# A change to a kernel

A Trainium2 kernel in Tile. Each change is traced through the code before it is run; then its result is given, and at the end why.

## The inputs

From the reference program:

~~~python
D_MODEL = 1024
BATCH = 1
SEQ = 256
DEPTH = 4
CTX_LEN = 256
GRID_W = 64
N_MIXERS = 3
CHUNK = 128
N_RET = (DEPTH + 2) // 3
N_MLSTM = (DEPTH + 1) // 3
N_RWKV = DEPTH // 3
RET_HEADS = 4
RET_DK = D_MODEL // RET_HEADS
RET_QK = RET_HEADS * RET_DK
RET_V = 2 * D_MODEL
RET_DV = RET_V // RET_HEADS
RET_IN = 2 * RET_QK + 2 * RET_V
ROPE_BASE = 10000.0
MLSTM_INNER = 2 * D_MODEL
MLSTM_HEADS = 4
MLSTM_DH = MLSTM_INNER // MLSTM_HEADS
QKV_BLOCK = 4
N_QKV_BLOCKS = MLSTM_INNER // QKV_BLOCK
MLSTM_CONV = 3
RWKV_N = 64
RWKV_HEADS = D_MODEL // RWKV_N
RWKV_DECAY_LORA = 64
RWKV_A_LORA = 64
DEEPNORM_ALPHA = (2.0 * DEPTH) ** 0.25
DEEPNORM_BETA = (8.0 * DEPTH) ** -0.25
LN_EPS = 1e-5
HEAD_NORM_EPS = 1e-6
RWKV_GN_EPS = 64e-5
kernel_name = "hybrid_retnet_mlstm_rwkv7_deepnorm_dit"
~~~

The reference program's inputs, by name, type and shape:

~~~text
x: float32 [1, 256, 1024]
c: float32 [1, 1024]
ctx: float32 [1, 256, 1024]
c_ctx: float32 [1024]
ada_w: float32 [4, 1024, 3072]
ada_b: float32 [4, 3072]
ln_g: float32 [4, 1024]
ln_b: float32 [4, 1024]
ret_w_in: float32 [2, 1024, 6144]
ret_decay: float32 [2, 2, 4]
ret_w_out: float32 [2, 2048, 1024]
ml_w_in: float32 [1, 1024, 4096]
ml_conv_w: float32 [1, 3, 2048]
ml_conv_b: float32 [1, 2048]
ml_w_qkv: float32 [1, 3, 512, 4, 4]
ml_gate_w: float32 [1, 2, 6144, 8]
ml_gate_b: float32 [1, 2, 8]
ml_skip: float32 [1, 2048]
ml_gn_g: float32 [1, 2048]
ml_w_out: float32 [1, 2048, 1024]
rk_mix: float32 [1, 6, 1024]
rk_w_rkvg: float32 [1, 4, 1024, 1024]
rk_w0: float32 [1, 2, 1024]
rk_w1: float32 [1, 2, 1024, 64]
rk_w2: float32 [1, 2, 64, 1024]
rk_a0: float32 [1, 2, 1024]
rk_a1: float32 [1, 2, 1024, 64]
rk_a2: float32 [1, 2, 64, 1024]
rk_k_k: float32 [1, 1024]
rk_k_a: float32 [1, 1024]
rk_r_k: float32 [1, 16, 64]
rk_gn_g: float32 [1, 1024]
rk_gn_b: float32 [1, 1024]
rk_w_out: float32 [1, 1024, 1024]
~~~

## The kernel

This version passes the check below. Parts that the changes do not touch are left out, as marked.

~~~python
from contextlib import ExitStack
import numpy as np
import concourse.bass as bass
import concourse.tile as tile
from concourse import mybir
F32 = mybir.dt.float32
F32R = mybir.dt.float32r
PSUM = bass.MemoryType.PSUM
DRAM = bass.MemoryType.DRAM
ACT = mybir.ActivationFunctionType
OP = mybir.AluOpType
D = 1024
KT = D // 128
T = 512
HALF = 256
ALPHA = (2.0 * 4) ** 0.25
LN_EPS = 1e-5
HEAD_EPS = 1e-6
GN_EPS = 64e-5
CTX, LAT = 0, 1
QSLOTS = dict(q=6, lnsq=2, lnt=2)
FILL = (1, 1, 0, 1, 1, 1, 0)
MSEQ = "Z0 Z2 F0 S0 X Z4 Z3 Z1 Z5 Z7 V0 R0 Z6 A F1 A W0 S1 V1 O0 F2 R1 W1 O1 A S2 V2 A R2 A F3 W2 S3 V3 R3 A W3 O2"
STN, FPM = 12, 2
LNV = (0, 1, 4)
S1, S2, GSTEP = 1, 2, 4
CS, AKN, GN, WN, RBN, KBN = 8, 8, 4, 4, 5, 2
ENG = (0, 0, 1, 1, 1, 0, 0, 0)
EARLY, FIN = 0, 3
TPW = 2, 4, 4
UPS = ()
ORDER = "P0 P1 G0 G1 G2 G3 H0 H1 H2 H3 I0 J0 A0 T0-1 T1-1 T2-1 T3-1"
CS2 = {"th": 2}
RET_SLOTS = dict(v=(8, "vh vl qh sg"), z=(5, "zl"), colb=(1, "colb"), m=(3, "mself mtmp"), p=(1, "p32"), s=(29, ""), lnpart=(1, "lnpart"))
ADA3 = 0, 0, 0, 0, 0, 0, 1, 6
REST = 12, 3, 0, 0
ML_SLOTS = dict(x=(8, "xc"), sd=(7, "sd sq gq gc"), s=(5, ""), w=(5, "xmr W rd dm"), wqk=(2, "wqkh lss ngm"), v=(9, "vh vl xcs szt xm gwt"), wv=(1, "wv"))
M1_SLOTS = dict(z=(12, "zh zl ng"), m=(4, "szr wqkl"), xm=(3, "acc cv Wl colb lnpart rxm"))
def f(ap):
    return ap.bitcast(F32)
class Norm:
# ... lines 42 to 68 left out
        for n, src in enumerate((x, q)):
            nc.tensor.matmul(self.sums[32 * j:32 * j + 32, n * HALF:n * HALF + HALF], net.ones[:, 0:32], src,
                             start=c < 4 and n == 0, stop=c >= 4 and n == 1, tile_position=(0, 32 * j))
    def stats(self):
        net, nc, i, st = self.net, self.net.nc, self.i, self.st
        col = net.pq.tile([128, 6], F32, tag="lncol", bufs=2, name="lncol")
        dm, v, rs = col[:, 0:2], col[:, 4:6], col[:, 2:4]
        part, pc = net.t("lnpart"), net.pt("ps", 4)
        nc.scalar.activation(part, self.sums, ACT.Copy, scale=1.0 / 32)
# ... lines 78 to 83 left out
        ps = net.rows(col[:, 0:4], T)
# ... lines 85 to 106 left out
    def late(self):
        nc = self.net.nc
        for k in range(KT):
            x = self.x[k]
            nc.gpsimd.tensor_tensor(out=x, in0=x, in1=self.rs, op=OP.mult)
            nc.gpsimd.tensor_scalar(out=x, in0=x, scalar1=self.cs[:, 2, k:k + 1], scalar2=self.cs[:, 3, k:k + 1], op0=OP.mult, op1=OP.add)
class Net:
    def __init__(self, es, tc, a, out, nlayers=4):
# ... lines 115 to 125 left out
        c = lambda name, *shape: self.const.tile([128, *shape], F32, name=name)
# ... lines 127 to 142 left out
        self.X = [self.px.tile([128, T], F32, tag=f"x{k}", name=f"x{k}") for k in range(KT)]
# ... lines 144 to 146 left out
    def rsqrt(self, out, x):
        self.nc.gpsimd.tensor_tensor(out=out, in0=x, in1=self.nhalf[:, 0:x.shape[-1]], op=OP.pow)
    def pool(self, es, name, bufs, **kw):
        return es.enter_context(self.tc.tile_pool(name=name, bufs=bufs, **kw))
    def filler(self, n=0):
        if self.fill and FILL[n]:
            self.ada(*self.fill.pop(0))
    def run_late(self):
        for ln in self.late:
            ln.late()
        self.late = []
    def open_pw(self, name, bufs=(3, 4, 4), side="right"):
        self.pw_bufs = bufs
        self.pw_es = ExitStack()
        self.pw = self.pool(self.pw_es, "pw" + name, 3, side=side)
    def open_po(self, name):
        self.po_es = ExitStack()
        self.po = self.pool(self.po_es, "po" + name, 4, space=PSUM)
    def open_slots(self, es, name, groups, side="left"):
        pool = self.pool(es, name, 1, side=side)
        self.groups.update({n: (pool, tag, bufs) for tag, (bufs, names) in groups.items() for n in names.split() + [""] * (tag == "s")})
    def t(self, name, dt=F32, n=512):
        pool, tag, bufs = self.groups.get(name) or self.groups[""]
        t = pool.tile([128, 512], dt, tag=tag, bufs=bufs, name=name)
        return t if n == 512 else t[:, 0:n]
    def q(self, name, n=HALF):
        tag = name if name in QSLOTS else "q"
        t = self.pq.tile([128, HALF], F32, tag=tag, bufs=QSLOTS[tag], name=name)
        return t if n == HALF else t[:, 0:n]
    def new_h(self, i=0):
        if i == 2:
            self.h32 = self.ph.tile([128, KT, 512], F32, tag="A", name="h32")
            return
        self.hA = self.ph.tile([128, KT, 512], F32R, tag="A", name="hA")
        self.hB = self.ph.tile([128, KT, 512], F32R, tag="B", name="hB")
        self.hH = [self.hA[:, k] for k in range(KT)]
        self.hL = [self.hB[:, k] for k in range(KT)]
    def pt(self, tag, n=512):
        pool = self.po if tag == "po" else self.psum
        t = pool.tile([128, 512], F32, tag=tag, name=tag)
        return t if n == 512 else t[:, 0:n]
    def raw(self, src, n):
        t = self.pw.tile([128, 1024], F32, tag="wraw", bufs=self.pw_bufs[0], name="wraw")
        self.nc.sync.dma_start(t.rearrange("p (k n) -> p k n", n=n), src)
        return t
    def split(self, t, n):
        nc = self.nc
        h = self.pw.tile([128, 1024], F32R, tag="wh", bufs=self.pw_bufs[1], name="wh")
        l = self.pw.tile([128, 1024], F32R, tag="wl", bufs=self.pw_bufs[2], name="wl")
        nc.scalar.activation(h, t, ACT.Copy)
        self.nsplit += 1
        (nc.gpsimd if self.nsplit % 4 in self.psplit else nc.vector).tensor_tensor(out=l, in0=t, in1=f(h), op=OP.subtract)
        r = lambda x: x.rearrange("p (k n) -> p k n", n=n)
        return r(h), r(l)
    def unit(self, w, n0, n=256, lo=0, hi=None):
        src = w[:, n0:n0 + n].rearrange("(k p) n -> p k n", p=128)
        out = []
        g = 1024 // n
        for k0 in range(lo, hi or src.shape[1], g):
            h, l = self.split(self.raw(src[:, k0:k0 + g], n), n)
            out += [(h[:, k], l[:, k]) for k in range(g)]
        return out
    def mm3(self, ps, lhs, rhs, start=True, stop=True):
        mm = self.nc.tensor.matmul
        mm(ps, lhs[0], rhs[0], start=start, stop=False)
        mm(ps, lhs[0], rhs[1], start=False, stop=False)
        mm(ps, lhs[1], rhs[0], start=False, stop=stop)
    def proj(self, w, c, lo, hi):
        ps = self.pt("pp", hi - lo)
        s = slice(c * 128, c * 128 + 128)
        for k in range(KT):
            self.mm3(ps, (w[k][0][:, s], w[k][1][:, s]), (self.hH[k][:, lo:hi], self.hL[k][:, lo:hi]), k == 0, k == KT - 1)
        return ps
    def first_proj(self, jobs, by_k=False, po=4):
        out = [self.pt("po" if n < po else "pp", T - lo) for n, (_, _, lo) in enumerate(jobs)]
        if by_k:
# ... lines 223 to 234 left out
        return out
    def halves(self, src, h, l, eng=None):
        self.nc.scalar.activation(h, src, ACT.Copy)
        (eng or self.nc.vector).tensor_tensor(out=l, in0=src, in1=f(h), op=OP.subtract)
        return h, l
    def ada(self, i, pieces, nb=4, slots=None):
        nc = self.nc
        if i not in self.mods:
            self.mods[i] = self.const.tile([128, 24, 2], F32, name=f"mod{i}")
        mod = self.mods[i]
        w = self.a["ada_w"]
        raw, cols, bank, small = slots or (self.raw, 1024, lambda: self.pt("ps"), lambda: self.q("adatr"))
# ... lines 247 to 261 left out
    def shift(self, i, k, st):
        return self.mods[i][:, k, st:st + 1]
    def scale1(self, i, k, st):
        return self.mods[i][:, 8 + k, st:st + 1]
    def gate(self, i, k, st):
        return self.mods[i][:, 16 + k, st:st + 1]
    def make_h(self, i, k, st, src, s, b):
        nc = self.nc
        sl = slice(st * HALF, st * HALF + HALF)
        out = self.h32[:, k, sl] if i == 2 else self.q("hfull")
        nc.vector.tensor_scalar(out=out, in0=src, scalar1=s, scalar2=b, op0=OP.mult, op1=OP.add)
        if i != 2:
            h, l = self.hH[k][:, sl], self.hL[k][:, sl]
            nc.scalar.activation(h, out, ACT.Copy)
            (nc.gpsimd if k % 2 else nc.vector).tensor_tensor(out=l, in0=out, in1=f(h), op=OP.subtract)
    def start(self):
        nc = self.nc
        units = self.first = [[], []]
        with ExitStack() as es:
            ps = self.pool(es, "st", 1, side="right")
            def raw(src, n):
                t = ps.tile([128, 1024], F32, tag="raw", bufs=STN, name="raw")
                nc.sync.dma_start(t.rearrange("p (k n) -> p k n", n=n), src)
                return t
# ... lines 286 to 298 left out
    def add_out(self, i, c, st, ps):
        sl = slice(st * HALF, st * HALF + HALF)
        x = self.X[c][:, sl]
        self.nc.vector.scalar_tensor_tensor(out=x, in0=ps, scalar=self.gate(i, c, st), in1=x, op0=OP.mult, op1=OP.add)
# ... lines 303 to 355 left out
    def columns(self, ps, parts):
        for n, (t, x) in enumerate(parts):
            self.nc.tensor.matmul(ps[:, t:t + 1], x, self.ones[:, 0:1], start=n == 0, stop=n == len(parts) - 1)
    def rows(self, col, n, tag="ps"):
        b = self.t("colb", n=n)
        self.nc.vector.tensor_copy(b.rearrange("p (t m) -> p t m", m=128), col.unsqueeze(2).broadcast_to([128, n // 128, 128]))
        ps = self.pt(tag, n)
        for t in range(n // 128):
            self.nc.tensor.matmul(ps[:, t * 128:t * 128 + 128], b[:, t * 128:t * 128 + 128], self.ident, start=True, stop=True)
        return ps
    def rsqrt_rows(self, squares, n, scale, eps, tag="ps"):
        nc = self.nc
        m = n // 128
        col = self.pq.tile([128, 4], F32, tag="col", bufs=2, name="col")[:, 0:m]
        pc = self.pt(tag, m)
        self.columns(pc, [(t, x[:, t * 128:t * 128 + 128]) for x in squares for t in range(m)])
        nc.scalar.activation(col, pc, ACT.Identity, scale=scale, bias=eps)
        self.rsqrt(col, col)
        return self.rows(col, n, tag)
    def retention(self, i, j):
# ... lines 376 to 378 left out
        with ExitStack() as es:
            cst = self.pool(es, f"rc{i}", 1)
            c = lambda name, *shape: cst.tile([128, *shape], F32, name=name)
# ... lines 382 to 399 left out
            def first(h):
                qk, v = self.ret_qk(h, *args), []
                self.ret_v(h, v, 0, w_in)
                return qk, v
# ... lines 404 to 450 left out
    def ret_v(self, h, v, u, w_in):
        w = self.unit(w_in, 2048 + 512 * h + 256 * u)
        o = slice(u * 256, u * 256 + 256)
        for tt in range(4):
            if u == 0:
                v.append((self.t("vh", F32R), self.t("vl", F32R)))
            ps = self.pt("pp", 256)
            s = slice(tt * 128, tt * 128 + 128)
            for k in range(KT):
                self.mm3(ps, (self.hH[k][:, s], self.hL[k][:, s]), w[k], k == 0, k == KT - 1)
            self.halves(ps, v[tt][0][:, o], v[tt][1][:, o])
    def ret_values(self, h, qk, v, w_in, w_out, streams, rope, w384, lg, lgx):
# ... lines 463 to 466 left out
        P = []
# ... lines 468 to 514 left out
    def mlstm(self, i, j):
        nc, a = self.nc, self.a
        w_in, w_out = a["ml_w_in"][j], a["ml_w_out"][j]
        with ExitStack() as es:
# ... lines 519 to 523 left out
            c = lambda name, *shape: cst.tile(list(shape), F32, name=name)
# ... lines 525 to 533 left out
            def gate_weights(g):
                ps = self.pt("ps")
                for k in range(4):
                    kt = 4 * g + k
                    wt = [t[:, k * 128:k * 128 + 128] for t in gwt[g]]
                    s, s2 = slice(k * 32, k * 32 + 32), slice(128 + k * 32, 160 + k * 32)
                    nc.tensor.matmul(ps[:, s], wt[0], gq[0][:, kt], start=True, stop=False)
                    nc.tensor.matmul(ps[:, s], wt[1], gq[1][:, kt], start=False, stop=True)
                    nc.tensor.matmul(ps[:, s2], wt[2], gq[2][:, kt], start=True, stop=True)
                for n, t in ((0, gcx), (1, gcv)):
                    nc.scalar.activation(t[:, 4 * g:4 * g + 4], ps[:, n * 128:n * 128 + 128].rearrange("p (k n) -> p k n", n=32), ACT.Copy)
            def gate_load(g):
                gwt[g] = [self.t("gwt") for _ in range(3)]
                for x in range(3):
                    nc.sync.dma_start(gwt[g][x].rearrange("p (k n) -> p k n", n=128), a["ml_wT"][x][:, 4 * g:4 * g + 4])
            xcd = self.dram.tile([8, 128, T], F32, name="xcd")
            xm, xc, gwt = [], [], {}
            xmd = self.dram.tile([16, 128, T], F32, name="xmd")
# ... lines 552 to 588 left out
            sz = [self.dram.tile([128, T], F32, name=f"sz{k}") for k in range(16)]
            xd = [self.dram.tile([128, T], F32, name=f"xe{k}") for k in range(KT)]
# ... lines 591 to 594 left out
            def Z(u):
                nonlocal cols
                w = self.unit(w_in, 2048 + u * 256)
                for cc in range(2):
                    ps = self.proj(w, cc, 0, T)
                    t = self.t("szt")
                    nc.scalar.activation(t, ps, ACT.Silu)
                    nc.sync.dma_start(sz[2 * u + cc], t)
                for _ in range(GSTEP):
                    cols = next(gates, None) or cols
            def F(h):
                nonlocal cols
                for cols in gates:
                    pass
                if h >= 2:
                    for c in range(4):
                        xc[4 * h + c] = self.t("xc")
                        nc.sync.dma_start(xc[4 * h + c], xcd[4 * h + c - 8])
                st["f", h] = self.ml_front(h, xc, cols[0], masks)
            def S(h):
                st["s", h] = self.ml_scores(h, st["f", h], *cols[1:])
            def V(h):
                st["v", h] = self.ml_v(h, xmd)
            def R(h):
                st["r", h] = self.ml_rd(st["s", h][1])
            def W(h):
                st["z", h] = self.ml_values(h, st["s", h][0], st["r", h], st["v", h], gng, sz, xc, skip)
            def O(h):
                self.out_rows(i, w_out, 512 * h, st["z", h], 0, (CTX, LAT))
            def X(_):
                self.X = [self.px.tile([128, T], F32, tag=f"x{k}", name=f"x{k}") for k in range(KT)]
                for k in range(KT):
                    nc.sync.dma_start(self.X[k], xd[k])
            def A(_):
                self.filler()
# ... lines 630 to 633 left out
    def ml_gates(self, gps, sel, gb, cst):
# ... lines 635 to 646 left out
        B, G = r("B"), r("G")
        def scan(out, x, op, other):
            nc.vector.tensor_tensor_scan(out=out[0:32], data0=other[0:32], data1=x[0:32], initial=0.0, op0=op[0], op1=op[1])
            yield
            init = 0.0
            for s in (slice(0, HALF), slice(HALF, T)):
                rv = lambda t: t[32:64, s][:, ::-1]
                nc.vector.tensor_tensor_scan(out=rv(out), data0=rv(other), data1=rv(x), initial=init, op0=op[0], op1=op[1])
                init = out[32:64, s.start:s.start + 1]
            yield
# ... lines 657 to 660 left out
        nc.scalar.activation(B, B, ACT.Exp, scale=-1.0)
        nc.vector.tensor_scalar(out=G, in0=G, scalar1=-1.0, scalar2=None, op0=OP.mult)
        dg = self.dram.tile([64, T], F32, name="dg")
        nc.sync.dma_start(dg, G)
        cols = []
        for t, nm in ((ig, "gcol"), (B, "ecol")):
            col = cst.tile([128, 4, 64], F32, name=nm)
# ... lines 668 to 673 left out
    def ml_front(self, h, xc, dg, masks):
# ... lines 675 to 681 left out
        ps = self.pt("ps")
# ... lines 683 to 686 left out
        if h:
            hA = self.ph.tile([128, KT, 512], F32R, tag="A", name="mA")
            hB = self.ph.tile([128, KT, 512], F32R, tag="B", name="mB")
            xt, ut = ([(t[:, c], t[:, 4 + c]) for c in range(4)] for t in (hA, hB))
        else:
            xt = [(self.t("zh", F32R), self.t("zl", F32R)) for c in range(4)]
            ut = [[self.px.tile([128, T], F32R, tag=f"x{2 * c + n}", name="mu") for n in range(2)] for c in range(4)]
# ... lines 694 to 714 left out
    def ml_scores(self, h, parts, gcol, ecol):
        nc = self.nc
        x, u, ng, ngm = parts
        SD = {}
        for jt in range(4):
# ... lines 720 to 734 left out
            for d in range(2):
                dm = self.t("dm", n=n)
                bias = gcol[:, jt, 32 * d + h:32 * d + h + 1]
                for sl, src in [(diag, ngm[d])] + [(p, ng[d]) for p in pieces[d]]:
                    nc.scalar.activation(dm[:, sl.start - lo:sl.stop - lo], src[:, sl], ACT.Exp, bias=bias)
                sd = self.t("sd") if jt < 2 else both[:, d * HALF:d * HALF + HALF]
                for sl in self.spans(jt, d):
                    o = slice(sl.start - lo, sl.stop - lo)
                    nc.vector.scalar_tensor_tensor(out=sd[:, o], in0=ps[:, o], scalar=512.0 ** -0.5, in1=dm[:, o], op0=OP.mult, op1=OP.mult)
                SD[jt, d] = sd
        pc = self.pt("ps", 8)
        add = lambda o, x, y: nc.gpsimd.tensor_tensor(out=o, in0=x, in1=y, op=OP.add)
        parts = []
# ... lines 748 to 757 left out
        den = self.pq.tile([128, 8], F32, tag="den", bufs=2, name="den")
# ... lines 759 to 764 left out
    def ml_rd(self, den):
        out = []
        for d in range(2):
            r = self.t("rd")
            self.nc.scalar.activation(r, self.rows(den[:, 4 * d:4 * d + 4], T), ACT.Copy)
            out.append(r)
        return out
    def ml_v(self, h, xmd):
# ... lines 773 to 776 left out
        for jt in range(4):
            ps = self.pt("ps")
            xm = self.t("xmr").rearrange("p (k n) -> p k n", n=128)
            nc.sync.dma_start(xm, xmd[k0:k0 + 4, :, jt * 128:jt * 128 + 128].rearrange("k p n -> p k n"))
            for c in range(4):
                s = slice(c * 128, c * 128 + 128)
                nc.tensor.matmul(ps[:, s], xm[:, c], wv[:, s], start=True, stop=True)
            vh, vl = self.t("vh", F32R), self.t("vl", F32R)
            nm = self.pq.tile([128, 1], F32, tag="nm", bufs=4, name="nm")
# ... lines 786 to 791 left out
    def ml_values(self, h, SD, rd, v, gng, sz, xc, skip):
# ... lines 793 to 795 left out
        for c in range(4):
            t = self.t("szr")
            nc.sync.dma_start(t, sz[k0 + c])
            szr.append(t)
        po = [self.pt("po") for _ in range(4)]
        for jt in range(4):
            vh, vl = v[jt]
            lo = 0 if jt < 2 else HALF
            n = T - lo
            W = self.t("W", n=n)
# ... lines 806 to 837 left out
    def spans(jt, d):
        if jt < 2:
            return [slice(jt * 128, T)] if d == 0 else [slice(0, T)] if jt else [slice(0, 128), slice(HALF, T)]
        return [slice(jt * 128, T)] if d == 0 else [slice(HALF, jt * 128 + 128)]
    def rwkv(self, i, j):
        nc, a = self.nc, self.a
        mm = nc.tensor.matmul
        with ExitStack() as es:
            prk = self.pool(es, "rk", 1)
            c = lambda name, *shape: prk.tile([128, *shape], F32, name=name)
            K = {}
# ... lines 849 to 854 left out
            def load(names):
                for nm, _ in names:
                    nc.sync.dma_start(K[nm], a["rk_" + nm])
            def load_rest():
                load(consts[4:])
                nc.vector.tensor_scalar(out=K["ka2"], in0=K["ka"], scalar1=-1.0, scalar2=2.0, op0=OP.mult, op1=OP.add)
                for nm in ("w0", "a0", "rk"):
                    nc.vector.tensor_scalar(out=K[nm], in0=K[nm], scalar1=0.5, scalar2=None, op0=OP.mult)
# ... lines 863 to 868 left out
            B = {nm: self.dram.tile([8, 128, T], F32, name="m" + nm) for nm in ("k", "kk", "r", "g", "z")}
            B["V"] = self.dram.tile([T, D], F32, name="mV")
            xd = [self.dram.tile([128, T], F32, name=f"xd{p}") for p in range(8)]
# ... lines 872 to 887 left out
            with ExitStack() as eo:
                self.groups = {}
                self.open_slots(eo, "ro", dict(s=(10, "")), side="right")
                z = [(self.t("zh", F32R), self.t("zl", F32R)) for _ in range(4)]
                for p, pair in enumerate(z):
                    self.halves(zc[p], *[x[:, 0:HALF] for x in pair], nc.gpsimd)
                    for j, t in last.items():
# ... lines 895 to 898 left out
    def rk_pair(self, tag):
        return [self.t(tag, F32R) for _ in range(2)]
    def rk_project(self, K, B, p1, p0, load_rest):
        nc, a = self.nc, self.a
        mm = nc.tensor.matmul
        cs = lambda name: p0.tile([128, 4, 128], F32, tag="cs", bufs=CS, name=name).rearrange("p q t -> p (q t)")
        h = self.h32
        xx = self.ph.tile([128, KT, 512], F32, tag="B", name="xx")
# ... lines 907 to 934 left out
        def mixed(m, k, sl=slice(0, T)):
            t = self.t("rxm")[:, sl]
            nc.vector.scalar_tensor_tensor(out=t, in0=xx[:, k, sl], scalar=K["mix"][:, m, k:k + 1], in1=h[:, k, sl], op0=OP.mult, op1=OP.add)
            return t
        def mix_split(m, sl=slice(0, T)):
            if sl.start == 0:
                hs = [self.rk_pair("szr") for _ in range(2)]
                for pool, tag, n in ((p0, "AD0", 1024), (p1, "W0", 1536), (p1, "W1", 1536)):
                    t = pool.tile([128, n], F32R, tag=tag, bufs=1, name="xk")
                    hs.append((t[:, 0:512], t[:, 512:1024]))
                hs += [self.rk_pair("zh") for _ in range(3)]
                self.hH, self.hL = zip(*hs)
            for k in range(KT):
                self.halves(mixed(m, k, sl), self.hH[k][:, sl], self.hL[k][:, sl])
        def lora(sl):
            for ps, (m, out, fn), w in zip(lps, loras, lw):
                for k in range(KT):
                    mm(ps[:, sl], w[:, k], mixed(m, k, sl), start=k == 0, stop=k == KT - 1)
                nc.scalar.activation(out[:, sl], ps[:, sl], fn)
        w = a["rk_w_rkvg"]
        loras = (1, K["tw"], ACT.Tanh), (4, K["ta"], ACT.Copy)
        lw = [p0.tile([128, KT, 128], F32, tag=tag, bufs=1, name="lw") for tag in ("LS", "O2")]
# ... lines 957 to 963 left out
        first = self.first_proj([(x, cc, 0) for x in wu for cc in range(2)])
        lps = [self.pt("ps") for _ in loras]
        lora(slice(0, T))
        for u in range(0, 4, 2):
            kk, nps = [], self.pt("ps")
            for p in range(2 * u, 2 * u + 4):
                if u and p % 2 == 0:
                    wk = self.unit(w[1], p * 128)
                ps = self.proj(wk, p % 2, 0, T) if u else first[p]
                t, t2 = cs("kt"), p1.tile([128, 768], F32, tag="AK", bufs=4, name="kkt")[:, 0:512]
# ... lines 974 to 979 left out
                j = 32 * (p % 4)
                mm(nps[j:j + 32], K["hs32"], s, start=True, stop=True, tile_position=(0, j))
            rn = cs("rn")
            nc.scalar.activation(rn, nps, ACT.Sqrt)
            nc.vector.tensor_scalar(out=rn, in0=rn, scalar1=1e-12, scalar2=None, op0=OP.max)
            nc.vector.reciprocal(rn, rn)
            for p in range(2 * u, 2 * u + 4):
                ps = self.pt("ps")
                j = 32 * (p % 4)
                mm(ps, K["hb32"][j:j + 32], rn[j:j + 32], start=True, stop=True, tile_position=(j, 0))
                t = kk[p % 4]
                nc.vector.tensor_tensor(out=t, in0=t, in1=ps, op=OP.mult)
                nc.sync.dma_start(B["kk"][p], t)
        return h, xx
    def rk_rest(self, K, B, xd, h, xx, few, pairs):
# ... lines 995 to 997 left out
        def mix(m):
            hs = []
            for k in range(KT):
                t = self.t("rxm")
                nc.vector.scalar_tensor_tensor(out=t, in0=xx[:, k], scalar=K["mix"][:, m, k:k + 1], in1=h[:, k], op0=OP.mult, op1=OP.add)
                hs.append(self.halves(t, *pairs[m](k)))
            return hs
        def keep(fn, ps, dst):
            for c in range(0, ps.shape[-1], 256):
                ev[0] += 1
                t = few[ev[0] % len(few)]
                nc.scalar.activation(t, ps[:, c:c + 256], fn)
                nc.sync.dma_start(dst[:, c:c + 256], t)
        def by_feature(hs, w, fn, dst):
            for u in range(4):
                wu = self.unit(w, u * 256)
                for cc in range(2):
                    ps = self.pt("pp")
                    s = slice(cc * 128, cc * 128 + 128)
                    for k in range(KT):
                        self.mm3(ps, (wu[k][0][:, s], wu[k][1][:, s]), hs[k], k == 0, k == KT - 1)
                    keep(fn, ps, dst[2 * u + cc])
                    yield
# ... lines 1021 to 1028 left out
        for u in range(4):
            wu = self.unit(w[2], u * 256)
            for tt in range(4):
                ps = self.pt("pp", 256)
                s = slice(tt * 128, tt * 128 + 128)
                for k in range(KT):
# ... lines 1035 to 1040 left out
    def rk_core(self, es, e0, K, B, xd, h, xx, p1, p0):
        nc = self.nc
        mm = nc.tensor.matmul
        pg = self.pool(es, "g2", 1, space=PSUM)
        pool = {}
        tl = lambda tag, n, *shape: pool.get(tag, p1).tile([128, *shape], F32, tag=tag, bufs=n, name=tag)
        def slot(name):
            p, tag, n = pool.get(name) or (p0, "cs", CS)
            return p.tile([128, 4, 128], F32, tag=tag, bufs=n, name=name)
        fin = lambda name: pool["fin"].tile([128, 4, 128], F32, tag="fin", bufs=FIN, name=name)
        bank = lambda tag: self.pt(tag).rearrange("p (q t) -> p q t", q=4)
        two = lambda: pg.tile([128, 4, 256], F32, tag="g2", bufs=2, name="g2")
        copy = lambda o, x: nc.scalar.activation(o, x, ACT.Copy)
        vcopy = lambda o, x: nc.vector.tensor_copy(o, x)
        cat = lambda t: t.rearrange("p h t -> p (h t)")
        class Ring:
            def __init__(self, tiles, init=lambda t: None):
                self.t, self.n, self.init = [], 0, init
                self.more(tiles)
            def more(self, tiles):
                self.t += tiles
                for t in tiles:
                    self.init(t)
            def next(self):
                self.n += 1
                return self.t[(self.n - 1) % len(self.t)]
        zero = lambda t: (nc.gpsimd if ENG[4] else nc.vector).memset(t, 0.0)
        own = lambda p, name, ms, *shape: [p.tile([128, *shape], F32, name=f"{name}{m}") for m in ms]
        few = [self.q(nm) for nm, n in QSLOTS.items() for _ in range(n)]
        f32r = lambda p, tag, n, cols: p.tile([128, cols], F32R, tag=tag, bufs=n, name=tag)
        def spare(k):
            if k < 2:
                return [f32r(p1, "AK", 4, 768)[:, 0:512] for _ in range(2)]
            if k < 5:
                t = f32r(p0, ("AD0", "LS", "O2")[k - 2], 1, 1024)
                return t[:, 0:512], t[:, 512:1024]
            if k < 7:
                return [self.px.tile([128, 512], F32R, tag=f"x{2 * k - 6 + n}", name="xv") for n in range(2)]
            return self.rk_pair("zh")
# ... lines 1080 to 1083 left out
        pa = self.ph.tile([128, 4, 2, 4, 2, 64], F32, tag="A", name="bdA")
        pb = self.ph.tile([128, 8, 4, 2, 64], F32, tag="B", name="bdB")
        rb, rk = Ring([pa[:, m] for m in (0, 1)], zero), Ring([pa[:, m] for m in (2, 3)][:KBN], zero)
        rV, rR = [Ring([pb[:, m] for m in ms], zero) for ms in ((0, 1), (2, 3))]
        M = pb[:, 4:8].rearrange("p u q h t -> p (u q) h t")
        zero(M)
        roff = Ring([t[:, k:k + 128].rearrange("p (q t) -> p q t", q=4) for t in few[:4] for k in (0, 128)])
        rLo = Ring([t.rearrange("p (t b) -> p t b", b=8) for t in few[4:8]])
        rW = Ring([p1.tile([128, 4, 2, 192], F32, tag=f"W{m}", bufs=1, name=f"W{m}") for m in range(2)], lambda t: nc.gpsimd.tensor_copy(
            t[:, :, :, 128:192], K["II"].unsqueeze(1).unsqueeze(1).broadcast_to([128, 4, 2, 64])))
        rRB = Ring([self.px.tile([128, 4, 128], F32, tag=f"x{m}", name=f"RB{m}") for m in range(4)])
        rL = Ring(own(p0, "eL", range(2), 4, 2, 65), lambda t: nc.vector.memset(t[:, :, :, 0:1], 1.0))
        block = lambda tag: p0.tile([128, 32, 32], F32, tag=tag, bufs=1, name=tag)
        rA = Ring([block("AD0")], zero)
        rAK = Ring([p1.tile([128, 4, 192], F32, tag="AK", bufs=4, name="AK") for _ in range(4)])
        S = {}
        Y, bon = {}, {}
        hrk = p1.tile([128, 8, 32], F32, name="hrk")
        for p in range(8):
            nc.vector.tensor_scalar(out=hrk[:, p], in0=K["hs32"], scalar1=K["rk"][:, p:p + 1], scalar2=None, op0=OP.mult)
        c0 = -0.5 * float(np.exp(-0.5))
        E_L, E_B, E_K, E_Y, E_V = [nc.gpsimd if x else nc.vector for x in ENG[:3] + ENG[6:8]]
        qcopy = copy if ENG[5] & 1 else vcopy
        gcopy = copy if ENG[5] & 2 else vcopy
        if ENG[3]:
            vcopy = copy
        chunk = lambda d, s: s if d == 0 else (3 - s if s < 4 else 11 - s)
        def prep(d, s0, hf):
            lo = 64 * min(chunk(d, s0), chunk(d, s0 + 1))
            tok, P = slice(lo, lo + 128), slice(4 * hf, 4 * hf + 4)
            tile_ = lo // 128
            st = lambda t: t.rearrange("p q (s t) -> p q s t", s=2)
            rev = (lambda t: t) if d == 0 else (lambda t: t[:, :, ::-1])
            def load(nm):
                t = slot(nm)
                nc.sync.dma_start(t, B[nm][P, :, tok].rearrange("q p t -> p q t"))
                return t
            kk, k, r_ = load("kk"), load("k"), load("r")
            z = two().rearrange("p (x q) (y t) -> p x (q y) t", x=2, y=2)
            for p in range(4):
                gp = 4 * hf + p
                for x, (w, tt) in enumerate((("w2", "tw"), ("a2", "ta"))):
                    r = slice(64 * (d ^ x), 64 * (d ^ x) + 64)
                    mm(z[:, x, p], K[w][r, gp * 128:gp * 128 + 128], K[tt][r, tok], start=True, stop=True, tile_position=(r.start, 0))
            em, th = slot("em"), slot("th")
            L = em
# ... lines 1130 to 1143 left out
            nc.vector.scalar_tensor_tensor(out=kk, in0=th, scalar=1.0, in1=kk, op0=OP.add, op1=OP.mult)
            bb, kb = rb.next(), rk.next()
            for h in range(2):
                r = slice(64 * h, 64 * h + 64)
                E_B.tensor_tensor(out=bb[r, :, :, h].rearrange("p s q t -> p q s t"), in0=st(rev(kk))[r], in1=st(em)[r], op=OP.mult)
            rs, es_ = (st(r_), eL[:, :, :, 1:65]) if d == 0 else (st(r_)[:, :, ::-1], eL[:, :, :, 64:0:-1])
            nc.vector.tensor_tensor(out=W[:, :, :, 64:128], in0=rs, in1=es_, op=OP.mult)
            for p in range(4):
                gp = 4 * hf + p
                nc.scalar.activation(th[:, p], th[:, p], ACT.Identity, scale=K["ka"][:, gp:gp + 1], bias=K["ka2"][:, gp:gp + 1])
            kd = th
            nc.gpsimd.tensor_tensor(out=kd, in0=th, in1=k, op=OP.mult)
            kv = st(kd) if d == 0 else st(kd)[:, :, ::-1]
            ev = st(em) if d == 0 else st(em)[:, :, :, ::-1]
            for h in range(2):
                r = slice(64 * h, 64 * h + 64)
                E_K.tensor_tensor(out=kb[r, :, :, h].rearrange("p s q t -> p q s t"), in0=kv[r], in1=ev[r], op=OP.mult)
            nc.gpsimd.tensor_tensor(out=kd, in0=kd, in1=r_, op=OP.mult)
            return [dict(d=d, s=s0 + x, hf=hf, ch=chunk(d, s0 + x), W=W[:, :, x], bb=bb[:, x], kb=kb[:, x], Dc=Dc[64:128, :, :, x], P=P, kr=(kd, tile_) if x else None)
                    for x in range(2)]
        def grams1(u, b0, AD):
            d, W = u["d"], u["W"]
            g = two()
            for p in range(4):
                mm(g[:, p, 0:192], cat(u["bb"][:, p]), W[:, p], start=True, stop=True)
            off = u["off"] = roff.next()
            for q in range(4):
                r, half = slice(32 * q, 32 * q + 32), q % 2
                (vcopy if half else copy)(AD[r, :, b0:b0 + 4].rearrange("p t q -> p q t"), g[r, :, 32 * half:32 * half + 32])
            for h in range(2):
                r = slice(64 * h, 64 * h + 32)
                copy(off[r], g[r, :, 32:64])
            t = u["RB"] = rRB.next()
            nc.vector.tensor_tensor(out=t[:, :, 0:64], in0=g[:, :, 64:128], in1=K["mrb"][:, d].unsqueeze(1).broadcast_to([128, 4, 64]), op=OP.mult)
            copy(t[:, :, 64:128], g[:, :, 128:192])
        def grams2(u):
            d, W = u["d"], u["W"]
            g = two()
            for p in range(4):
                mm(g[:, p, 0:192], cat(u["kb"][:, p]), W[:, p], start=True, stop=True)
            if u["kr"]:
                kr, tile_ = u["kr"]
                key, o = (tile_, u["hf"]), g[:, 2:4, 192:256]
                for p in range(4):
                    j = slice(32 * p, 32 * p + 32)
                    mm(o[j], hrk[:, 4 * u["hf"] + p], kr[:, p], start=True, stop=True, tile_position=(0, 32 * p))
                if key not in bon:
                    bon[key] = p1.tile([128, 2, 64], F32, tag="bon", bufs=4, name="bon")
                    copy(bon[key], o)
                else:
                    nc.vector.tensor_tensor(out=bon[key], in0=bon[key], in1=o, op=OP.add)
            t = u["AK"] = rAK.next()
            nc.vector.tensor_tensor(out=t[:, :, 0:128], in0=g[:, :, 0:128], in1=K["mak"][:, d].unsqueeze(1).broadcast_to([128, 4, 128]), op=OP.mult)
            copy(t[:, :, 128:192], g[:, :, 128:192])
        def solve(n, AD):
            LS = p0.tile([128, 1056], F32, tag="LS", bufs=1, name="LS")
# ... lines 1200 to 1210 left out
            A = LS.rearrange("p (k x) -> p k x", x=528)[:, :, 0:512].rearrange("p k (a b) -> p k a b", b=32)
            for s in range(1, 15):
                m = 15 - s
                t = p0.tile([128, 112], F32, tag="sol", bufs=1, name="sol")[:, 0:2 * m * s].rearrange("p (k a b) -> p k a b", k=2, b=s)
# ... lines 1215 to 1221 left out
        def whole(units, O1, O2, los):
            quarters = [(32 * q, slice(32 * q, 32 * q + 32)) for q in range(4)]
            part = lambda name: tl(name, 1, 16, 32)
            wide = lambda: bank("ps").rearrange("p q t -> p (q t)").rearrange("p (b t) -> p b t", t=32)
            ps, Pm = wide(), part("Pm")
            for b in range(16):
                for o, r in quarters:
                    mm(ps[r, b], los[b // 8][r, :, b % 8], O2[r, :, b], start=True, stop=True, tile_position=(o, o))
            nc.vector.tensor_tensor(out=Pm, in0=ps, in1=K["m16"][:, 2].unsqueeze(1).broadcast_to([128, 16, 32]), op=OP.add)
            ps, MT = wide(), part("MT")
            for b in range(16):
                for o, r in quarters:
                    mm(ps[r, b], O1[r, :, b], Pm[r, b], start=True, stop=True, tile_position=(o, o))
            for q, (o, r) in enumerate(quarters):
                (vcopy if q % 2 else copy)(M[r, :, q // 2, 32 * (q % 2):32 * (q % 2) + 32], ps[r])
            ps = wide()
            for b in range(16):
                for o, r in quarters:
                    mm(ps[r, b], Pm[r, b], O1[r, :, b], start=True, stop=True, tile_position=(o, o))
            copy(MT, ps)
            ps, Q = wide(), part("Pm")
            low = [(64 * h, slice(64 * h, 64 * h + 32), 64 * h + 32, slice(64 * h + 32, 64 * h + 64)) for h in range(2)]
            for b in range(16):
                for h, (o, r, o2, r2) in enumerate(low):
                    mm(ps[r2, b], units[b // 4]["off"][r, b % 4], M[r, b, h, 0:32], start=True, stop=True, tile_position=(o, o2))
            for h, (o, r, o2, r2) in enumerate(low):
                (qcopy if h else copy)(Q[r2], ps[r2])
            ps = wide()
            for b in range(16):
                for o, r, o2, r2 in low:
                    mm(ps[r2, b], MT[r2, b], Q[r2, b], start=True, stop=True, tile_position=(o2, o2))
            for h, (o, r, o2, r2) in enumerate(low):
                (qcopy if h else copy)(M[r2, :, h, 0:32], ps[r2])
            for m, u in enumerate(units):
                ps = bank("ps")
                for p in range(4):
                    mm(ps[:, p], cat(M[:, 4 * m + p]), u["RB"][:, p], start=True, stop=True)
                u["G"] = tl("G", GN, 4, 128)
                (gcopy if m % 2 else copy)(u["G"], ps)
        yseen = {}
        def step(u):
            d, s, hf, ch, W, AK, G = u["d"], u["s"], u["hf"], u["ch"], u["W"], u["AK"], u["G"]
            s0 = S[d, hf]
            V = rV.next()
            for h in range(2):
                r = slice(64 * h, 64 * h + 64)
                nc.sync.dma_start(V[r, :, h], B["V"][64 * ch:64 * ch + 64].rearrange("s (p h f) -> s p h f", p=8, h=2)[:, u["P"], h])
            ps = bank("pp")
            for p in range(4):
                mm(ps[0:64, p], AK[:, p, 0:64], cat(V[:, p]), start=True, stop=s == 0)
                if s:
                    mm(ps[0:64, p], W[:, p, 0:64], cat(s0[:, p]), start=False, stop=True)
            R = rR.next()
            for h in range(2):
                (copy if h else vcopy)(R[64 * h:64 * h + 64, :, h], ps[0:64, :, 64 * h:64 * h + 64])
            f_ = bank("pp")
            m = 64 if s == 7 else 128
            for p in range(4):
                mm(f_[0:m, p], AK[:, p, 64:64 + m], cat(V[:, p]), start=True, stop=False)
                if s:
                    mm(f_[0:m, p], W[:, p, 64:64 + m], cat(s0[:, p]), start=False, stop=False)
                mm(f_[0:m, p], G[:, p, 0:m], cat(R[:, p]), start=False, stop=True)
            if s < 7:
                for h in range(2):
                    nc.vector.tensor_tensor(out=s0[64 * h:64 * h + 64, :, h], in0=f_[64:128, :, 64 * h:64 * h + 64],
                                            in1=u["Dc"][:, h].unsqueeze(2).broadcast_to([64, 4, 64]), op=OP.mult)
            key = ch // 2, hf
            if key not in Y:
                Y[key] = pool["Y"].tile([128, 4, 128], F32, tag=f"Y{ch // 2 % 2}{hf}", bufs=1, name="Y")
            y = Y[key][ch % 2 * 64:ch % 2 * 64 + 64]
            yseen[key] = yseen.get(key, ()) + (ch,)
            if yseen[key].count(ch) == 1:
                copy(y, f_[0:64])
            else:
                nc.vector.tensor_tensor(out=y, in0=f_[0:64], in1=y, op=OP.add)
            if len(yseen[key]) == 4:
                finish(*key)
        end = dict(z=[], last={})
        def early():
            e0.close()
            self.open_pw("t", TPW, "left")
            end["units"] = [self.unit(self.a["rk_w_out"][0:512], u * 256) for u in range(4)]
            t = end["z"][0]
            for p in range(8):
                nc.sync.dma_start(few[p], B["z"][p, :, 0:HALF])
            for p in range(4):
                self.halves(few[p], t[:, p, 0, 0:HALF], t[:, p, 1, 0:HALF])
            self.X = [self.px.tile([128, 512], F32, tag=f"x{k}", name=f"x{k}") for k in range(KT)]
            for k in range(KT):
                nc.sync.dma_start(self.X[k], xd[k])
        def finish(j, hf):
# ... lines 1313 to 1324 left out
            v, sg = fin("v"), fin("g")
            nc.sync.dma_start(cat(v), B["V"][tok, 512 * hf:512 * hf + 512])
            nc.sync.dma_start(sg, B["g"][P, :, tok].rearrange("q p t -> p q t"))
            bt = bank("ps")[:, 0, 0:8]
            mm(bt.rearrange("p (q h) -> p q h", h=2), bon[j, hf].rearrange("p s t -> p (s t)"),
               self.ident.rearrange("p (q c) -> p q c", c=32)[:, :, 0:2], start=True, stop=True)
            bc = tl("bc", 2, 8)
            copy(bc, bt)
            v3 = v.rearrange("p q (h j) -> p (q h) j", h=2)
            E_V.tensor_tensor(out=v3, in0=v3, in1=b3(bc), op=OP.mult)
            o, bn = bank("ps"), bank("ps")
            for p in range(4):
                mm(o[:, p], Y[j, hf][:, p], self.ident, start=True, stop=True)
            for p in range(4):
                mm(bn[:, p], v[:, p], self.ident, start=True, stop=True)
            z = fin("z") if j < 2 or not hf else K["w2"][:, 512 * (j - 2):512 * (j - 1)].rearrange("p (q t) -> p q t", q=4)
            for p in range(4):
# ... lines 1342 to 1349 left out
            else:
                if not end["z"]:
                    t = self.ph.tile([128, 4, 2, 512], F32R, tag="A", name="z0")
# ... lines 1353 to 1355 left out
        U, AD, O = {}, {}, {}
        def P(n, d):
            u = prep(d, n // 2 * 2, n % 2)
            U.setdefault(n, [None] * 4)[d::2] = u
            if n == 0:
                first(REST[1 + d])
        def G(n, m):
            if n not in AD:
                AD[n] = rA.next()
            grams1(U[n][m], 4 * m, AD[n])
        def H(n, m):
            grams2(U[n][m])
        def I(n, m):
            O[n] = solve(n, AD[n])
            if n == 0:
                first(99)
                second()
        def J(n, m):
            whole(U[n], *O[n])
        def T(n, m):
            step(U[n][m])
            if n == 7 and m == EARLY:
                early()
        def A(n, m):
            if self.nl > 3:
                self.ada(3, range(ADA3[n - 1] if n else 0, ADA3[n]), 4, (raw, 512, lambda: two().rearrange("p q t -> p (q t)"), lambda: few[8]))
        def second():
# ... lines 1383 to 1390 left out
            rW.more(own(p2, "W", range(2, WN), 4, 2, 192))
            rRB.more(own(p2, "RB", range(RBN), 4, 128))
            rA.more(own(p2, "AD", range(1, 2), 32, 32))
            rAK.more(own(p2, "AK", range(4, AKN), 4, 192))
            for d in range(2):
                for hf in range(2):
                    S[d, hf] = p2.tile([128, 4, 2, 64], F32, name=f"S{d}{hf}")
                    zero(S[d, hf])
        def raw(src, n):
            t = slot("adaw")
            nc.sync.dma_start(cat(t).rearrange("p (k n) -> p k n", n=n), src)
            return cat(t)
        stages = dict(P=P, G=G, H=H, I=I, J=J, T=T, A=A)
        for n in range(-1, 10):
# ... lines 1405 to 1409 left out
    def run(self):
        for i in range(self.nl):
            (self.retention, self.mlstm, self.rwkv)[i % 3](i, i // 3)
        self.m1_es.close()
        self.pw_es.close()
        self.po_es.close()
def host(inp):
# ... lines 1417 to 1436 left out
    rope = np.zeros((128, 2, 2, HALF), np.float32)
    for ci, pos in enumerate((t // 64, t % 64)):
        ang = inv[:, None] * pos[None, :].astype(np.float32)
        rope[0:64, ci, 0] = rope[64:128, ci, 0] = np.cos(ang)
# ... lines 1441 to 1451 left out
    a["ml_cw"] = c(n["ml_conv_w"][0].reshape(3, 16, 128).transpose(2, 0, 1))
    for nm, src in (("ml_cb", "ml_conv_b"), ("ml_skip", "ml_skip"), ("ml_gng", "ml_gn_g")):
        a[nm] = c(n[src][0].reshape(16, 128).T)
    gw = np.zeros((128, 3, 16, 32), np.float32)
    gw[..., :16] = n["ml_gate_w"][0].reshape(2, 3, 16, 128, 8).transpose(3, 1, 2, 0, 4).reshape(128, 3, 16, 16)
# ... lines 1457 to 1471 left out
    a["rk_mix"] = c(n["rk_mix"][0].reshape(6, 8, 128).transpose(2, 0, 1))
    for nm, src in (("kk", "k_k"), ("ka", "k_a"), ("gng", "gn_g"), ("gnb", "gn_b"), ("rk", "r_k")):
        a["rk_" + nm] = c(n["rk_" + src][0].reshape(8, 128).T)
    for nm in ("w0", "a0"):
        a["rk_" + nm] = c(n["rk_" + nm][0].reshape(2, 8, 128).transpose(2, 0, 1))
# ... lines 1477 to 1479 left out
    one = lambda x: x.astype(np.float32)
# ... lines 1481 to 1491 left out
def kernel(**inputs):
    import concourse.bacc as bacc
    from concourse.bass_utils import run_bass_kernel_spmd
    arrays = host(inputs)
    nc = bacc.Bacc("TRN2", target_bir_lowering=False, num_devices=1, dynamic_dma_scratch_size=1024)
    a = {k: nc.dram_tensor(k, v.shape, F32, kind="ExternalInput").ap() for k, v in arrays.items()}
    o = {"outT": nc.dram_tensor("outT", (D, HALF), F32, kind="ExternalOutput").ap()}
    with tile.TileContext(nc, schedule_with_timeline_sim=True) as tc, ExitStack() as es:
        Net(es, tc, a, o).run()
    r = run_bass_kernel_spmd(nc, [arrays], core_ids=[0])
    return np.ascontiguousarray(r.results[0]["outT"].T)[None]
~~~

## The check

Each version is built for the chip and then run in the instruction-level simulator with its race detector on. The run must end, and the outputs must be finite and agree with the reference within bounds. A version can fail by a data race, a semaphore race, a deadlock, NaN or inf, wrong values, a read of memory that it has not written, or a refusal by the build. The simulator fills memory that was never written with NaN and refuses most reads of bytes that still belong to an earlier tile. Tile gives a tile its slot at its first write; tiles of one tag take their slots in the order in which the code first writes them, while other ready work may be reordered; a deadlock over slots is found when the kernel is built. The race detector takes semaphore waits and drains, with what follows from them, as order. Queue order serves between TensorE's matmuls and transposes, except in the row-tile case below; on another engine it does not order a compute instruction's write after an earlier compute instruction's read, whatever the distance. It also counts as data races, when nothing orders them, two engines on one PSUM bank and 32-partition quadrant, reads included; two matmuls from different row tiles of one tiling mode into one bank and quadrant; and two Pool instructions in which different Q7 cores both read or both write the same 16 partitions, the cores being counted from each operand's start partition. A wait on an engine's compute instruction covers its earlier compute instructions. Most reads of SBUF or PSUM bytes last written under another tensor's name are refused, padding included.

## Change 1, to the kernel above

~~~diff
--- before.py
+++ after.py
@@ -1098,6 +1098,7 @@
         rAK = Ring([p1.tile([128, 4, 192], F32, tag="AK", bufs=4, name="AK") for _ in range(4)])
         S = {}
         Y, bon = {}, {}
+        heads = [(h, slice(64 * h, 64 * h + 64)) for h in range(2)]
         hrk = p1.tile([128, 8, 32], F32, name="hrk")
         for p in range(8):
             nc.vector.tensor_scalar(out=hrk[:, p], in0=K["hs32"], scalar1=K["rk"][:, p:p + 1], scalar2=None, op0=OP.mult)
@@ -1161,11 +1162,15 @@
             nc.gpsimd.tensor_tensor(out=kd, in0=kd, in1=r_, op=OP.mult)
             return [dict(d=d, s=s0 + x, hf=hf, ch=chunk(d, s0 + x), W=W[:, :, x], bb=bb[:, x], kb=kb[:, x], Dc=Dc[64:128, :, :, x], P=P, kr=(kd, tile_) if x else None)
                     for x in range(2)]
+        def gram(g, x, W):
+            for p in range(4):
+                for h, r in heads:
+                    o = 64 * (h ^ p % 2)
+                    mm(g[o:o + 64, p, 0:192], x[r, p, h], W[r, p], start=True, stop=True, tile_position=(64 * h, o))
         def grams1(u, b0, AD):
             d, W = u["d"], u["W"]
             g = two()
-            for p in range(4):
-                mm(g[:, p, 0:192], cat(u["bb"][:, p]), W[:, p], start=True, stop=True)
+            gram(g, u["bb"], W)
             off = u["off"] = roff.next()
             for q in range(4):
                 r, half = slice(32 * q, 32 * q + 32), q % 2
@@ -1179,8 +1184,7 @@
         def grams2(u):
             d, W = u["d"], u["W"]
             g = two()
-            for p in range(4):
-                mm(g[:, p, 0:192], cat(u["kb"][:, p]), W[:, p], start=True, stop=True)
+            gram(g, u["kb"], W)
             if u["kr"]:
                 kr, tile_ = u["kr"]
                 key, o = (tile_, u["hf"]), g[:, 2:4, 192:256]
@@ -1255,7 +1259,9 @@
             for m, u in enumerate(units):
                 ps = bank("ps")
                 for p in range(4):
-                    mm(ps[:, p], cat(M[:, 4 * m + p]), u["RB"][:, p], start=True, stop=True)
+                    for h, r in heads:
+                        o = 64 * (h ^ p % 2)
+                        mm(ps[o:o + 64, p], M[r, 4 * m + p, h], u["RB"][r, p], start=True, stop=True, tile_position=(64 * h, o))
                 u["G"] = tl("G", GN, 4, 128)
                 (gcopy if m % 2 else copy)(u["G"], ps)
         yseen = {}
@@ -1263,24 +1269,30 @@
             d, s, hf, ch, W, AK, G = u["d"], u["s"], u["hf"], u["ch"], u["W"], u["AK"], u["G"]
             s0 = S[d, hf]
             V = rV.next()
+            src = B["V"][64 * ch:64 * ch + 64].rearrange("s (p h f) -> s p h f", p=8, h=2)
             for h in range(2):
-                r = slice(64 * h, 64 * h + 64)
-                nc.sync.dma_start(V[r, :, h], B["V"][64 * ch:64 * ch + 64].rearrange("s (p h f) -> s p h f", p=8, h=2)[:, u["P"], h])
-            ps = bank("pp")
-            for p in range(4):
-                mm(ps[0:64, p], AK[:, p, 0:64], cat(V[:, p]), start=True, stop=s == 0)
-                if s:
-                    mm(ps[0:64, p], W[:, p, 0:64], cat(s0[:, p]), start=False, stop=True)
+                for odd in range(2):
+                    o = 64 * (h ^ odd)
+                    nc.sync.dma_start(V[o:o + 64, odd::2, h], src[:, u["P"].start + odd:u["P"].stop:2, h])
+            ps = self.pt("pp", 256).rearrange("p (q f) -> p q f", q=4)
+            for n, (x, y) in enumerate(((AK, V), (W, s0))[:2 if s else 1]):
+                for p in range(4):
+                    for h, r in heads:
+                        q = h ^ p % 2 if n == 0 else h
+                        half = slice(64 * q, 64 * q + 64)
+                        mm(ps[r, p], x[half, p, 0:64], y[half, p, h], start=n == 0 and p == 0, stop=n == (s > 0) and p == 3, tile_position=(64 * q, 64 * h))
             R = rR.next()
-            for h in range(2):
-                (copy if h else vcopy)(R[64 * h:64 * h + 64, :, h], ps[0:64, :, 64 * h:64 * h + 64])
+            for h, r in heads:
+                (copy if h else vcopy)(R[r, :, h], ps[r])
             f_ = bank("pp")
             m = 64 if s == 7 else 128
             for p in range(4):
-                mm(f_[0:m, p], AK[:, p, 64:64 + m], cat(V[:, p]), start=True, stop=False)
-                if s:
-                    mm(f_[0:m, p], W[:, p, 64:64 + m], cat(s0[:, p]), start=False, stop=False)
-                mm(f_[0:m, p], G[:, p, 0:m], cat(R[:, p]), start=False, stop=True)
+                mm(f_[0:m, p], AK[:, p, 64:64 + m], cat(V[:, p]), start=p == 0, stop=False)
+            for n, (x, c, y) in enumerate(((W, 64, s0), (G, 0, R))[0 if s else 1:]):
+                for p in range(4):
+                    for o in range(0, m, 64):
+                        for h, r in heads:
+                            mm(f_[o:o + 64, p, 64 * h:64 * h + 64], x[r, p, c + o:c + o + 64], y[r, p, h], start=False, stop=n == (s > 0) and p == 3 and h == 1, tile_position=(64 * h, o))
             if s < 7:
                 for h in range(2):
                     nc.vector.tensor_tensor(out=s0[64 * h:64 * h + 64, :, h], in0=f_[64:128, :, 64 * h:64 * h + 64],
~~~

### Trace

**Step 1. The hunks.**
- Hunk 1 adds `heads = [(0, 0:64), (1, 64:128)]`.
- Hunk 2 adds `gram`: eight 64-row matmuls into `g` (tag `g2`, [128, 4, 256] fp32, 4 KiB per partition, two banks), output partitions `o = 64 * (h ^ p % 2)`, tile `(64*h, o)`. `grams1` calls it.
- Hunk 3: `grams2` calls `gram` with `kb`.
- Hunk 4, `whole`: the G matmul splits per head into `bank("ps")` ([128, 4, 128] fp32, one bank), with the same `o`.
- Hunk 5, `step`: V is loaded by four DMAs with swapped halves for odd p. `ps` becomes [128, 4, 64] of a `pp` tile, with head h on partitions `r`. The R copies read `ps[r]`. The `f_` matmuls for W and G split into 64×64 tiles, and the start flags move.

**Step 2. Banks and quadrants in `gram`.** `%` binds tighter than `^`, so `o = 64 * (h ^ (p % 2))`. Each p spans 256 × 4 = 1024 bytes, so p = 0, 1 lie in the first bank and p = 2, 3 in the second.

| p | h | row tile | output partitions | bytes |
|---|---|---|---|---|
| 0 | 0 | 0 | 0:64 | 0–767 |
| 0 | 1 | 64 | 64:128 | 0–767 |
| 1 | 0 | 0 | 64:128 | 1024–1791 |
| 1 | 1 | 64 | 0:64 | 1024–1791 |
| 2 | 0 | 0 | 0:64 | 2048–2815 |
| 3 | 1 | 64 | 0:64 | 3072–3839 |

Do two row tiles write one bank and quadrant? (p0, h0) from row tile 0 and (p1, h1) from row tile 64 both write partitions 0:64, quadrants 0 and 1, of the first bank. (p0, h1) from row tile 64 and (p1, h0) from row tile 0 both write quadrants 2 and 3 of that bank, and they are issued back to back. The second bank repeats this with p = 2, 3. All eight matmuls have K = 64 and M = 64, so they are of one tiling mode.

**Step 3. Does anything order those pairs?** All eight are TensorE instructions into one tile `g`, with no other engine's instruction between them in the loop. Their operands `bb` and `W` are complete after `prep`, so no data wait falls between (p0, h1) and (p1, h0). Tile gives two TensorE instructions queue order only.

The Trainium skill, "PSUM — Partial Sum Buffer", states that different row tiles cannot access one bank at the same time and that software must synchronise them. It also states that a different address in the same bank and quadrant still collides. The column offset 0 against 1024 therefore does not help. The check excludes queue order across row tiles and counts such a pair as a data race.

The tiled matmuls in the passing `whole` differ: `tile_position=(o, o)` and `(o, o2)` tie each row tile to its own output quadrant in every `ps`. The XOR removes that tie here. `ORDER` runs "G0" right after "P0 P1", so the race sits in the first `grams1`.

**Step 4. Are operands and outputs of `gram` legal and written?** `x[r, p, h]` is [64, 64] starting at partition 64h, `W[r, p]` is [64, 192] at 64h, and the output starts at `o`. These match `tile_position=(64 * h, o)`. `bb[r, :, :, h]` is written in `prep`. For each p the two heads cover partitions 0:64 and 64:128, columns 0:192, so the later reads of `g[..., 0:192]` meet written bytes. Every matmul has `start=True, stop=True`; clearing the bits leaves the earlier data readable.

**Step 5. Layout seen by the readers in `grams1`.** Before the change, the block-diagonal `cat(bb[:, p])` put head h on partitions 64h for every p. Now odd p has head 0 on 64:128. The copies into `AD`, `off` and `RB` are unchanged, so all three carry the swap. If `solve` (partly left out) keeps partitions, `M` carries it too, and `copy(M[r, :, q // 2, ...], ps[r])` still files partitions 0:64 under index 0.

In hunk 4, for p = 1 and h = 0, `M[0:64, 4m+1, 0]` and `RB[0:64, 1]` both hold true head 1, and the output goes to `o = 64`. G thus returns to true head 1 on 64:128, which matches `R[r, :, h]`. The swap cancels.

**Step 6. Bank use in hunk 4.** `ps` is 4 × 128 × 4 = 2048 bytes, one bank. (p0, h0) writes 0:64 from row tile 0, and (p1, h1) writes 0:64 from row tile 64. (p0, h1) and (p1, h0) share 64:128. This is the same unordered pattern, met later at "J0".

**Step 7. V loads and stale blocks.** For hf = 0 and odd = 1, `src[:, 1:4:2, h]` goes to `V[o:o+64, 1::2, h]` with `o = 64 * (h ^ 1)`. Both shapes are [64, 2, 64]. A given p parity always writes the same block, so the other block keeps the zero from `Ring(..., zero)`. `AK` for odd p has head 0 on 64:128, where V now holds head 0. `mm(f_[0:m, p], AK[:, p, ...], cat(V[:, p]))` therefore yields head h in columns 64h.

**Step 8. The first `ps` group of `step`.** With n = 0, `q = h ^ p % 2`, and the output is `ps[r, p]`. For h = 0, p = 0 uses row tile 0 and p = 1 uses row tile 64, both into partitions 0:64 of one bank. That is a third instance of the race.

The flags hold. `start` is set at p = 0 for each h and clears only that head's two quadrants. p = 1..3 overwrite on clear bits, and n = 1 accumulates. With s = 0, `n == (s > 0)` gives the stop at n = 0, p = 3. The copies `R[r, :, h]` use Vector for partitions 0:64 and Scalar for 64:128, which are different quadrants.

**Step 9. The `f_` group.** `start=p == 0` clears the bank on 0:m, p = 1..3 overwrite, and the W and G terms add onto set bits. With s = 0 the list is only `(G, 0, R)`, and with s = 7 `o` takes only 0. For fixed p and o, h = 0 (row tile 0) and h = 1 (row tile 64) write `f_[o:o+64, p, ...]` back to back, in the same bank and quadrants, at columns 0:64 and 64:128. This is a fourth instance.

**Step 10. Space, slots and waits.** No new tag or SBUF tile appears. `pt("pp", 256)` still takes one bank, and the `pp` allocation order is unchanged. No explicit wait is removed. The driver loop over `stages` is partly left out.

**Step 11. Weighing.** Tile positions agree with operand partitions, the swap cancels in value, and every read meets written bytes, so a refusal by the build, NaN or wrong values is not expected ahead of the race. The row-tile conflict is present on every schedule in four places. The forecast is a data race reported first in `gram`, called from the first `grams1`, between matmuls of row tiles 0 and 64 into one bank and quadrant of `g2`.

Verdict before the run: it fails with a data race (chance of passing: 5 in 100).

### Result

The version failed with a data race.

~~~text
PsumBankConflict: PSUM bank conflict (core 0): PE WRITE(g2_10908) and the earlier PE WRITE(g2_10908) both use PSUM bank 4, partitions 64-95, and nothing orders them: the earlier instruction is PE instruction #6112 and engine PE is only synchronized with PE instructions through #6054. PSUM collision: two Tensor Engine matmuls from different row tiles (stationary operands at SBUF partitions 64 and 0, tiling mode 64x64) write the same PSUM bank quadrant (partitions 64-127 and 64-127) without ordering. The PE array runs different row tiles of one tiling mode concurrently; on trn2 this is NRT error 1004 (PSUM_COLLISION) at 4 or more fp32 columns per matmul and silently wrong sums at 1-2 columns.
Prior Instruction I-10910 :  PE Matmult wait:S[DVE_49]>=1184 out=[dt.float32@g2_10908_set+65536:[[1024, 64], [1, 192]]] in=[dt.float32@W0_10503_set+98304:[[1536, 64], [1, 192]], dt.float32@bdA_10492_set+262208:[[4096, 64], [1, 64]]] start_tensor_calc=True stop_tensor_calc=True tile_size=(64, 64) tile_position=(64, 64) 
Current Instruction I-10911 :  PE Matmult out=[dt.float32@g2_10908_set+65792:[[1024, 64], [1, 192]]] in=[dt.float32@W0_10503_set+384:[[1536, 64], [1, 192]], dt.float32@bdA_10492_set+128:[[4096, 64], [1, 64]]] start_tensor_calc=True stop_tensor_calc=True tile_size=(64, 64) tile_position=(0, 64) 
~~~

## Trying a fix

Steps 2 and 3 found it: I-10910 is (p0, h1), tile (64, 64), and I-10911 is (p1, h0), tile (0, 64), both in bank 4, partitions 64-127 of g2_10908. Steps 6, 8 and 9 name the other places. The fix tried here gives each row tile its own quadrants or bank.

~~~diff
--- before.py
+++ after.py
@@ -1166,6 +1166,5 @@
             for p in range(4):
                 for h, r in heads:
-                    o = 64 * (h ^ p % 2)
-                    mm(g[o:o + 64, p, 0:192], x[r, p, h], W[r, p], start=True, stop=True, tile_position=(64 * h, o))
+                    mm(g[r, p, 0:192], x[r, p, h], W[r, p], start=True, stop=True, tile_position=(64 * h, 64 * h))
         def grams1(u, b0, AD):
             d, W = u["d"], u["W"]
@@ -1261,6 +1260,5 @@
                 for p in range(4):
                     for h, r in heads:
-                        o = 64 * (h ^ p % 2)
-                        mm(ps[o:o + 64, p], M[r, 4 * m + p, h], u["RB"][r, p], start=True, stop=True, tile_position=(64 * h, o))
+                        mm(ps[r, p], M[r, 4 * m + p, h], u["RB"][r, p], start=True, stop=True, tile_position=(64 * h, 64 * h))
                 u["G"] = tl("G", GN, 4, 128)
                 (gcopy if m % 2 else copy)(u["G"], ps)
@@ -1271,35 +1269,29 @@
             V = rV.next()
             src = B["V"][64 * ch:64 * ch + 64].rearrange("s (p h f) -> s p h f", p=8, h=2)
-            for h in range(2):
-                for odd in range(2):
-                    o = 64 * (h ^ odd)
-                    nc.sync.dma_start(V[o:o + 64, odd::2, h], src[:, u["P"].start + odd:u["P"].stop:2, h])
+            for h, r in heads:
+                nc.sync.dma_start(V[r, :, h], src[:, u["P"], h])
             ps = self.pt("pp", 256).rearrange("p (q f) -> p q f", q=4)
             for n, (x, y) in enumerate(((AK, V), (W, s0))[:2 if s else 1]):
                 for p in range(4):
                     for h, r in heads:
-                        q = h ^ p % 2 if n == 0 else h
-                        half = slice(64 * q, 64 * q + 64)
-                        mm(ps[r, p], x[half, p, 0:64], y[half, p, h], start=n == 0 and p == 0, stop=n == (s > 0) and p == 3, tile_position=(64 * q, 64 * h))
+                        mm(ps[r, p], x[r, p, 0:64], y[r, p, h], start=n == 0 and p == 0, stop=n == (s > 0) and p == 3, tile_position=(64 * h, 64 * h))
             R = rR.next()
             for h, r in heads:
                 (copy if h else vcopy)(R[r, :, h], ps[r])
-            f_ = bank("pp")
+            f_ = two()[:, 0::2].rearrange("p h (q f) -> p q h f", q=4)
             m = 64 if s == 7 else 128
-            for p in range(4):
-                mm(f_[0:m, p], AK[:, p, 64:64 + m], cat(V[:, p]), start=p == 0, stop=False)
-            for n, (x, c, y) in enumerate(((W, 64, s0), (G, 0, R))[0 if s else 1:]):
+            for n, (x, c, y) in enumerate([(AK, 64, V)] + [(W, 64, s0)] * (s > 0) + [(G, 0, R)]):
                 for p in range(4):
                     for o in range(0, m, 64):
                         for h, r in heads:
-                            mm(f_[o:o + 64, p, 64 * h:64 * h + 64], x[r, p, c + o:c + o + 64], y[r, p, h], start=False, stop=n == (s > 0) and p == 3 and h == 1, tile_position=(64 * h, o))
+                            mm(f_[o:o + 64, p, h], x[r, p, c + o:c + o + 64], y[r, p, h], start=n == 0 and p == 0, stop=n == 1 + (s > 0) and p == 3, tile_position=(64 * h, o))
             if s < 7:
                 for h in range(2):
-                    nc.vector.tensor_tensor(out=s0[64 * h:64 * h + 64, :, h], in0=f_[64:128, :, 64 * h:64 * h + 64],
+                    nc.vector.tensor_tensor(out=s0[64 * h:64 * h + 64, :, h], in0=f_[64:128, :, h],
                                             in1=u["Dc"][:, h].unsqueeze(2).broadcast_to([64, 4, 64]), op=OP.mult)
             key = ch // 2, hf
             if key not in Y:
                 Y[key] = pool["Y"].tile([128, 4, 128], F32, tag=f"Y{ch // 2 % 2}{hf}", bufs=1, name="Y")
-            y = Y[key][ch % 2 * 64:ch % 2 * 64 + 64]
+            y = Y[key][ch % 2 * 64:ch % 2 * 64 + 64].rearrange("p q (h f) -> p q h f", h=2)
             yseen[key] = yseen.get(key, ()) + (ch,)
             if yseen[key].count(ch) == 1:
~~~

Without the XOR, each row tile keeps its own quadrants in `gram`, `whole` and `ps`, and the plain V layout fits again. For `f_`, head h gets its own bank of a `g2` tile, as `z` does in `prep`, so four tiles hit four bank halves. New risks are the longer use of `g2`, whose two slots are freed within each function, and the four-dimensional views of `f_` and `y`. These weigh little. Chance of passing: 83 in 100.

The patched version passed the check.

The pass confirms that the reported collision is gone and shows no second fault in what it keeps, though the version was not run on a chip. The patch cures the fault by placement, without added waits, and mends all four places, but no run tested its hunks alone. It gives up the crossed tiles of the XOR and the swapped V layout, and `f_` now holds two banks of `g2` instead of one of `pp`. That the `g2` slots are freed within each function rests, for `prep` and `ada`, on lines left out; the pass shows only that no slot deadlock arose.

## Why change 1 failed

Matmuls from different row tiles of one tiling mode may not write one bank and quadrant together, even at different columns, unless software orders them, as the Trainium skill, "PSUM — Partial Sum Buffer", states; a chip would raise the collision error here, so the harm is real. Before the change these lines were full-row matmuls over all 128 rows, which left no second row tile to collide with.

The trace in hindsight. Steps 2 and 3 decided it: they named the reported pair, issued back to back in `gram`, with operands from the `bb` ring and thus in `grams1`. One sentence of step 8 is false by the printed code: `ENG[3]` is 1, so `if ENG[3]: vcopy = copy` puts both `R[r, :, h]` copies on Scalar, not one on Vector; the verdict does not rest on it. Step 5 rested on `solve`, partly left out, and its claim that the swap cancels in value stays untested, since the patched version drops the swap. The failing run did not reach the instances in steps 6, 8 and 9. The patched version removes them by placement, and its pass supports step 8 on the start flags in the simulator, since `ps` keeps `start=n == 0 and p == 0`.

To carry over. When a full-row matmul is split into row tiles, list for each output bank and 32-partition quadrant which row tiles write it; two row tiles of one tiling mode on one bank and quadrant can collide even at different columns unless synchronisation orders them, and TensorE queue order does not. Give each row tile its own quadrants, or its own bank where the outputs must share partitions, or make the later write wait for the earlier one.
